# A change to a kernel

A Trainium2 kernel in raw Bass for eight cores. Each change is traced through the code before it is run; then its result is given, and at the end why.

## The inputs

From the reference program:

~~~python
D_MODEL = 1024
BATCH = 8
SEQ = 2048
DEPTH = 1
DEC_BATCH = 128
DEC_SEQ = 1
PAST_LEN = 16384
PAGE_SIZE = 128
POOL_WINDOWS = (2, 4, 8, 16)
N_POOL_GROUPS = len(POOL_WINDOWS)
POOL_WIDTH = D_MODEL // 2
POOL_GROUP = POOL_WIDTH // N_POOL_GROUPS
POOL_STATE = max(POOL_WINDOWS) - 1
GMLP_WIDTH = D_MODEL // 2
N_GMLP_GROUPS = 4
GMLP_GROUP = GMLP_WIDTH // N_GMLP_GROUPS
CHUNK = 128
D_FF = -(-8 * D_MODEL // (3 * 256)) * 256
IN_WIDTH = POOL_WIDTH + 2 * GMLP_WIDTH + 2 * D_MODEL
EPS = 1e-6
kernel_name = "pool_gmlp_gated_hybrid_step"
def setup_inputs(seed: int = 0) -> dict:
    key = jax.random.key(seed)
    ks = jax.random.split(key, 20)
    f32 = jnp.float32
    def nrm(k, shape, scale):
        return jax.random.normal(k, shape, f32) * scale
    def gain(k, shape):
        return 1.0 + 0.02 * jax.random.normal(k, shape, f32)
    return {
        "x_prompt": nrm(ks[0], (BATCH, SEQ, D_MODEL), 1.0),
        "x_sample": nrm(ks[1], (DEC_BATCH, DEC_SEQ, D_MODEL), 1.0),
        "state_pool": nrm(ks[2], (DEPTH, DEC_BATCH, POOL_STATE, POOL_WIDTH), 1.0),
        "w_in": nrm(ks[3], (DEPTH, D_MODEL, IN_WIDTH), D_MODEL ** -0.5),
        "g_mix": gain(ks[4], (DEPTH, D_MODEL)),
        "w_pool": nrm(ks[5], (DEPTH, N_POOL_GROUPS, POOL_GROUP, POOL_GROUP), POOL_GROUP ** -0.5),
        "s_pool": gain(ks[6], (DEPTH, POOL_WIDTH)),
        "w_s": nrm(ks[7], (DEPTH, N_GMLP_GROUPS, CHUNK, CHUNK), CHUNK ** -0.5),
        "b_s": gain(ks[8], (DEPTH, N_GMLP_GROUPS, CHUNK)),
        "g_v": gain(ks[9], (DEPTH, GMLP_WIDTH)),
        "w_pool_out": nrm(ks[10], (DEPTH, POOL_WIDTH, D_MODEL), POOL_WIDTH ** -0.5),
        "w_gmlp_out": nrm(ks[11], (DEPTH, GMLP_WIDTH, D_MODEL), GMLP_WIDTH ** -0.5),
        "w_out": nrm(ks[12], (DEPTH, D_MODEL, D_MODEL), D_MODEL ** -0.5),
        "g_ffn": gain(ks[13], (DEPTH, D_MODEL)),
        "w_gate": nrm(ks[14], (DEPTH, D_MODEL, D_FF), D_MODEL ** -0.5),
        "w_up": nrm(ks[15], (DEPTH, D_MODEL, D_FF), D_MODEL ** -0.5),
        "w_down": nrm(ks[16], (DEPTH, D_FF, D_MODEL), D_FF ** -0.5),
        "g_final": gain(ks[17], (D_MODEL,)),
    }
~~~

## The kernel

This version passes the check below. Parts that the changes do not touch are left out, as marked.

~~~python
import numpy as np
from contextlib import ExitStack
import concourse.bass as bass
import concourse.mybir as mybir
from concourse.bass_utils import run_bass_kernel_spmd
F32 = mybir.dt.float32
BF16 = mybir.dt.bfloat16
AF = mybir.ActivationFunctionType
ALU = mybir.AluOpType
D = 1024
DFF = 2816
NF = DFF // 128
SEQ = 2048
NSMP = 16
NCORES = 8
TPS = 1024
NSUP = SEQ // TPS
TW = TPS + NSMP
EPS = 1e-6
NBANK = 8
NU = 22
UE = 1024
NFT = 6
NHB = 3
NCOL = 96
UNITS = {'v': 4, 'a': 4, 'u': 4, 'po': 4, 'e': 20, 'wo': 8, 'h': 44, 'd': 22}
# ... lines 27 to 31 left out
NUNIT = _n
class Sig:
    def __init__(self, handle, step):
        self.handle = handle
        self.step = step
        self.n = 0
        self.at = {}
    def up(self, key):
        self.n += self.step
        self.at[key] = self.n
        return self.handle, self.step
class Still:
    def __getattr__(self, name):
        return lambda *a, **k: self
class Eng:
    def __init__(self, e, counting):
        self.e = e
        self.counting = counting
        self.past = {}
    def wait_ge(self, sig, key):
        v = sig.at.get(key, 0) if self.counting else sig.at[key]
        if self.past.get(sig, 0) < v:
            self.past[sig] = v
            if not self.counting:
                self.e.wait_ge(sig.handle, v)
def build_nc():
    nc = bass.Bass("TRN2", target_bir_lowering=False)
    def din(name, shape):
        return nc.dram_tensor(name, list(shape), F32, kind="ExternalInput").ap()
    def dout(name, shape):
        return nc.dram_tensor(name, list(shape), F32, kind="ExternalOutput").ap()
# ... lines 63 to 88 left out
    with es:
        def sb(name, shape, dt):
            return es.enter_context(nc.sbuf_tensor(name, list(shape), dt))
        def ps(name, shape, dt):
            return es.enter_context(nc.psum_tensor(name, list(shape), dt))
# ... lines 94 to 96 left out
        AB = sb("AB", [128, 4 * 528], F32)
# ... lines 98 to 103 left out
        MP = sb("MP", [128, 4, D], BF16)
# ... lines 105 to 145 left out
        PS = [ps("ps%d" % i, [128, 512], F32) for i in range(NBANK)]
        PSB = [p[:, :].bitcast(BF16).rearrange("p (k t) -> p k t", k=8) for p in PS]
        sigs = []
        def signal(name, step=1):
            sig = Sig(es.enter_context(nc.semaphore(name)), step)
            sigs.append(sig)
            return sig
# ... lines 153 to 200 left out
        landed_w = [signal("landed_w%d" % i, 16) for i in range(NU)]
        landed_x = [signal("landed_x%d" % i, 16) for i in range(9)]
        landed_xs = [signal("landed_xs%d" % i, 16) for i in range(4)]
        landed_c = {n: signal("landed_" + n, 16) for n in (
# ... lines 205 to 208 left out
        def unit(s, what, i=0):
            if s == 0:
                return UNIT0[what] + i
            return NUNIT + UNIT0[what] + i - (UNITS['po'] if UNIT0[what] > UNIT0['po'] else 0)
        NFETCH = 2 * NUNIT - UNITS['po']
        def unit_source(n):
            m = n if n < NUNIT else n - NUNIT
            return m if n < NUNIT or m < UNIT0['po'] else m + UNITS['po']
        def unit_view(s, what, i, k):
            return ring[:, unit(s, what, i) % NU, :].rearrange("p (k m) -> p k m", k=k)
        def tiles(s):
            return [(i, 128, i * 128) for i in range(8)] + ([(8, NSMP, TPS)] if s == 1 else [])
        def chunks(s):
            if s == 1:
                return [(0, 384, [0, 1, 2]), (384, 384, [3, 4, 5]), (768, 256 + NSMP, [6, 7, 8])]
            return [(0, 512, [0, 1, 2, 3]), (512, 512, [4, 5, 6, 7])]
        def chunk_of(s, t):
            return next(i for i, c in enumerate(chunks(s)) if t in c[2])
        def rows(t):
            return 128 if t < 8 else NSMP
        def wo_order(s):
            ts = tiles(s)
            return ts if s == 0 else ts[:3] + ts[8:] + ts[3:8]
        def down_order(s):
            ts = tiles(s)
            if s == 0:
                return [(h, t) for h in (0, 1) for t in ts]
            return [(0, t) for t in ts[:6] + ts[8:] + ts[6:8]] + [(1, t) for t in ts[8:] + ts[:8]]
        def gate_order(s):
            return [(s, d, ci) for q in range(4) for ci in range(len(chunks(s))) for d in (2 * q, 2 * q + 1)]
        def ffn_order(s):
            groups = [(0, 1, 2, 3)] + [(f, f + 1) for f in range(4, NF, 2)]
            return [(f, ci) for fs in groups for ci in range(len(chunks(s))) for f in fs]
        LASTC = {0: 1, 1: 2}
        def norm_src(key):
            kind, s, t = key
            return xstage[t % 4] if kind == 'm' and s == 1 and t < 8 else xbuf[:rows(t), t, :]
# ... lines 246 to 252 left out
        def col(key):
            k = cols.setdefault(key, len(cols))
            assert k < NCOL
            return slice(k, k + 1)
        def hb_slot(key):
            return hb_of.setdefault(key, len(hb_of) % NHB)
        def ft_slot(key):
            return ft_of.setdefault(key, len(ft_of) % NFT)
        def ps_of(key):
            return PS[bank_of.get(key, 0)]
        def psb_of(key):
            return PSB[bank_of.get(key, 0)]
        def a_buffer(q, g):
            return AB[:, g * 528:(g + 1) * 528] if q < 2 else AB[:, (g % 2) * 1056:(g % 2) * 1056 + 1040]
        def seg_chunks(q):
            return [(0, q)] if q < 2 else [(1, ci) for ci in range(3)]
        def pe_program(pe):
            nbank = [0]
            def bank(key, sig, of):
                b = nbank[0] % NBANK
                nbank[0] += 1
                bank_of[key] = b
                if b in bank_read:
                    pe.wait_ge(*bank_read[b])
                bank_read[b] = (sig, of)
                return b
            def weights(s, what, i, k):
                n = unit(s, what, i)
                pe.wait_ge(landed_w[n % NU], n)
                return unit_view(s, what, i, k)
            bank_read.clear()
            def transposes(key):
                r = rows(key[2])
                b = bank(('tr',) + key, act_hT, key)
                pe.wait_ge(dve_h, key)
                ins = None
                for kc in range(8):
                    ins = pe.e.transpose(out=PSB[b][:, kc, :r], in_=hb[:r, hb_slot(key), kc * 128:(kc + 1) * 128],
                                         identity=ident_b[:r, :r])
                ins.then_inc(*pe_tr.up(key))
            def v_piece(s, t, i):
                if i == 0:
                    bank(('v', s, t), act_gv, (s, t))
                    pe.wait_ge(act_hT, ('m', s, t))
                w = weights(s, 'v', i, 2)
                for k in (0, 1):
                    ins = pe.e.matmul(out=ps_of(('v', s, t))[:, :], lhsT=hT[:, 2 * i + k, t * 128:(t + 1) * 128],
                                      rhs=w[:, k, :], start=(i + k == 0), stop=(2 * i + k == 7))
                if i == 3:
                    ins.then_inc(*pe_v.up((s, t)))
                unit_read[unit(s, 'v', i)] = (pe_v, (s, t))
# ... lines 304 to 313 left out
            def a_piece(s, g, ci, i):
                c0, W, tl = chunks(s)[ci]
                k = (s, g, ci)
                if i == 0:
                    b = bank(('a',) + k, act_a, k if 8 not in tl else (g, 's'))
                    for t in tl:
                        pe.wait_ge(act_hT, ('m', s, t))
                w = weights(s, 'a', i, 2)
                for kk in (0, 1):
                    ins = pe.e.matmul(out=ps_of(('a',) + k)[:, :W], lhsT=w[:, kk, g * 128:(g + 1) * 128],
                                      rhs=hT[:, 2 * i + kk, c0:c0 + W], start=(i + kk == 0), stop=(2 * i + kk == 7))
                if i == 3:
                    ins.then_inc(*pe_a.up(k))
                unit_read[unit(s, 'a', i)] = (pe_a, k)
# ... lines 328 to 353 left out
            def pool_matrix(g):
                pe.wait_ge(dve_c, 'wp')
                w = weights(0, 'po', g, 2)
                for h in (0, 1):
                    b = bank(('mf', g, h), act_mf, (g, h))
                    pe.e.matmul(out=PS[b][:, :], lhsT=wpT_b[:, g, :], rhs=w[:, h, :], start=True, stop=True) \
                        .then_inc(*pe_mf.up((g, h)))
                unit_read[unit(0, 'po', g)] = (pe_mf, (g, 1))
            def npp_rows(g):
                b = bank(('np', g), act_np, g)
                for ci in range(3):
                    pe.wait_ge(act_a, (1, g, ci))
                pe.e.transpose(out=PS[b][:15, 0:128], in_=a_buffer(2, g)[:, TPS + 1:TPS + 16],
                               identity=ident_f[:, :]).then_inc(*pe_np.up(g))
            def smp_sums(g):
                b = bank(('smp', g), dve_smp, g)
                pe.wait_ge(landed_c['stb0'], 0)
                pe.wait_ge(landed_c['stb1'], 0)
                pe.wait_ge(landed_c['sel'], 0)
                for i in (0, 1):
                    ins = pe.e.matmul(out=PS[b][:, 0:NSMP], lhsT=stb[:, i, g * 128:(g + 1) * 128], rhs=sel[:, i, g, :],
                                      start=(i == 0), stop=(i == 1))
                ins.then_inc(*pe_smp.up(g))
# ... lines 377 to 422 left out
                    b = bank(('wo',) + key, dve_xo, key)
                    for d in range(8):
                        pe.wait_ge(dve_m, (s, d, chunk_of(s, t)))
                        w = weights(s, 'wo', 4 * half + d // 2, 2)
                        if t < 8:
                            ins = pe.e.matmul(out=PS[b][:r, :], lhsT=mergedT[:, d, c0:c0 + r], rhs=w[:, d % 2, :],
                                              start=(d == 0), stop=(d == 7))
                        else:
                            ins = pe.e.matmul(out=PS[b][32 * (d % 4):32 * (d % 4) + r, :],
                                              lhsT=mergedT[:, d, c0:c0 + r], rhs=w[:, d % 2, :], start=(d < 4),
                                              stop=(d >= 4), skip_group_check=True, tile_position=(0, 32 * (d % 4)))
                        unit_read[unit(s, 'wo', 4 * half + d // 2)] = (pe_wo, key)
                    ins.then_inc(*pe_wo.up(key))
            def ffn_pair(s, f, ci):
                c0, W, tl = chunks(s)[ci]
                j, o, key = f // 2, (f % 2) * 128, (s, f, ci)
                b = bank(('fg',) + key, act_si, key)
                for t in tl:
                    pe.wait_ge(act_hT, ('f', s, t))
                for i in (0, 1):
                    w = weights(s, 'h', 4 * j + i, 4)
                    for kk in range(4):
                        ins = pe.e.matmul(out=PS[b][:, :W], lhsT=w[:, kk, o:o + 128], rhs=hT[:, 4 * i + kk, c0:c0 + W],
                                          start=(i + kk == 0), stop=(i + kk == 4))
                    unit_read[unit(s, 'h', 4 * j + i)] = (pe_fg, key)
                ins.then_inc(*pe_fg.up(key))
                b = bank(('fu',) + key, dve_ac, key)
                for i in (0, 1):
                    w = weights(s, 'h', 4 * j + 2 + i, 4)
                    for kk in range(4):
                        ins = pe.e.matmul(out=PS[b][:, :W], lhsT=w[:, kk, o:o + 128], rhs=hT[:, 4 * i + kk, c0:c0 + W],
                                          start=(i + kk == 0), stop=(i + kk == 4))
                    unit_read[unit(s, 'h', 4 * j + 2 + i)] = (pe_fu, key)
                ins.then_inc(*pe_fu.up(key))
            def down(s, half, t, r, c0, last):
                key = (s, half, t)
                b = bank(('dn',) + key, dve_xd, key)
                for f in range(NF):
                    pe.wait_ge(dve_ac, (s, f, chunk_of(s, t)))
                    w = weights(s, 'd', 11 * half + f // 2, 2)
                    if t < 8:
                        ins = pe.e.matmul(out=PS[b][:r, :], lhsT=actT[:, f, c0:c0 + r], rhs=w[:, f % 2, :],
                                          start=(f == 0), stop=(f == NF - 1))
                    else:
                        ins = pe.e.matmul(out=PS[b][32 * (f % 4):32 * (f % 4) + r, :], lhsT=actT[:, f, c0:c0 + r],
                                          rhs=w[:, f % 2, :], start=(f < 4), stop=(f >= NF - 4), skip_group_check=True,
                                          tile_position=(0, 32 * (f % 4)))
                    if last and f % 2 == 1 and f < NF - 1:
                        ins.then_inc(*pe_du.up((s, half, f // 2)))
                        unit_read[unit(s, 'd', 11 * half + f // 2)] = (pe_du, (s, half, f // 2))
                ins.then_inc(*pe_dn.up(key))
                if last:
                    unit_read[unit(s, 'd', 11 * half + 10)] = (pe_dn, key)
            pe.wait_ge(dve_c, 'ones')
            pe.wait_ge(landed_c['grow'], 0)
            for h in (0, 1):
                b = bank(('bc', h), dve_c, ('gA', h))
                pe.e.matmul(out=PS[b][:, :], lhsT=ones[0:1, :], rhs=gfin[0:1, h * 512:(h + 1) * 512], start=True,
                            stop=True).then_inc(*pe_bc.up(h))
            pe.wait_ge(dve_c, 'ident')
            for t in range(6):
                transposes(('m', 0, t))
            for i in range(4):
                for t in range(4):
                    v_piece(0, t, i)
                if i == 1:
                    transposes(('m', 0, 6))
            for t in range(4, 8):
                if t == 7:
                    transposes(('m', 0, 7))
                for i in range(4):
                    v_piece(0, t, i)
            for i in range(4):
                for g in range(4):
                    a_piece(0, g, 0, i)
            for g in range(4):
                for i in range(4):
                    a_piece(0, g, 1, i)
            for i in range(4):
                for g in range(4):
                    u_piece(0, g, 0, i)
            for g in range(4):
                spatial(0, g, 0)
            for g in range(4):
                for i in range(4):
                    u_piece(0, g, 1, i)
                spatial(0, g, 1)
            for g in range(4):
                pool_matrix(g)
            for s in range(NSUP):
                if s == 1:
                    for t in range(8):
                        for i in range(4):
                            v_piece(1, t, i)
                    v_decode()
                    for g in range(4):
                        for ci in range(3):
                            for i in range(4):
                                a_piece(1, g, ci, i)
                        smp_sums(g)
                        if g > 0:
                            npp_rows(g - 1)
                    for ci in range(3):
                        for g in range(4):
                            for i in range(4):
                                u_piece(1, g, ci, i)
                            if (ci, g) == (0, 0):
                                b = bank(('nps',), act_np, 'nps')
                                for gg in range(4):
                                    pe.wait_ge(act_a, (gg, 's'))
                                    ins = pe.e.transpose(out=PS[b][:NSMP, gg * 128:(gg + 1) * 128], in_=aTs[:, gg, :],
                                                         identity=ident_f[:, :])
                                ins.then_inc(*pe_np.up('nps'))
                                npp_rows(3)
                            spatial(1, g, ci)
                order = gate_order(s)
                gates(order[0])
                gates(order[1])
                for i, k in enumerate(order):
                    products(k)
                    if i + 2 < len(order):
                        gates(order[i + 2])
                ts = wo_order(s)
                fo = ffn_order(s)
                n = len(ts)
                for i, (t, r, c0) in enumerate(ts):
                    w_out_tile(s, t, r, c0)
                    if i >= 2:
                        transposes(('f', s, ts[i - 2][0]))
                ffn_pair(s, *fo[0])
                transposes(('f', s, ts[n - 2][0]))
                ffn_pair(s, *fo[1])
                transposes(('f', s, ts[n - 1][0]))
                for f, ci in fo[2:]:
                    ffn_pair(s, f, ci)
                for i, (half, (t, r, c0)) in enumerate(down_order(s)):
# ... lines 559 to 561 left out
        def act_program(act):
# ... lines 563 to 566 left out
            def norm_square(key):
                r = rows(key[2])
                hi = hb_slot(key)
                if hi in hb_pe:
                    act.wait_ge(pe_tr, hb_pe[hi])
                hb_pe[hi] = key
                act.wait_ge(dve_c, 'ss')
                act.e.activation(out=hb[:r, hi, :], in_=norm_src(key), func=AF.Square, accum_out=ss[:r, col(key)]) \
                    .then_inc(*act_sq.up(key))
            def y_square(s, half, t):
                key = ('y', s, half, t)
                r = rows(t)
                ji = njunk[0] % 2
                njunk[0] += 1
                if ji in junk_of:
                    act.wait_ge(act_sq, junk_of[ji])
                junk_of[ji] = key
                act.wait_ge(dve_xd, (s, half, t))
                act.e.activation(out=junk[:r, ji, :], in_=xbuf[:r, t, half * 512:(half + 1) * 512], func=AF.Square,
                                 accum_out=ss[:r, col(key)]).then_inc(*act_sq.up(key))
            def hT_copy(key):
                kind, s, t = key
                r = rows(t)
                act.wait_ge(pe_tr, key)
                if kind == 'f':
                    act.wait_ge(pe_gb, (s, 7, LASTC[s]))
                if kind == 'm' and s == 1:
                    act.wait_ge(pe_fu, (0, NF - 1, LASTC[0]))
                act.e.activation(out=hT[:, :, t * 128:t * 128 + r], in_=psb_of(('tr',) + key)[:, :, :r], func=AF.Copy) \
                    .then_inc(*act_hT.up(key))
            def ft_take(key, sig, of):
                fi = ft_slot(key)
                if fi in ft_read:
                    act.wait_ge(*ft_read[fi])
                    ft_wait[key] = ft_read[fi]
                ft_read[fi] = (sig, of)
                return fi
            def v_tile(s, t):
                key = ('v', s, t)
                r = rows(t)
                fi = ft_take(key, dve_v, (s, t) if t < 8 else 'out')
                if t < 8:
                    act.wait_ge(pe_v, (s, t))
                    act.e.activation(out=ft[:, fi, :], in_=ps_of(key)[:, :], func=AF.Gelu_apprx_tanh) \
                        .then_inc(*act_gv.up((s, t)))
                else:
                    act.wait_ge(dve_vd, ('v', 3))
                    act.e.activation(out=ft[:r, fi, :], in_=ft[:r, fi, :], func=AF.Gelu_apprx_tanh) \
                        .then_inc(*act_gv.up((s, t)))
                act.wait_ge(act_gv, (s, t))
                act.wait_ge(dve_c, 'ss')
                if s == 1:
                    act.wait_ge(pe_dn, (0, 1, 7))
                act.e.activation(out=vtok[:r, t, :], in_=ft[:r, fi, :], func=AF.Square, accum_out=ss[:r, col(key)]) \
                    .then_inc(*act_sq.up(key))
            def a_copy(s, g, ci):
                c0, W, tl = chunks(s)[ci]
                act.wait_ge(pe_a, (s, g, ci))
                if s == 0:
                    if ci == 1:
                        act.wait_ge(dve_halo, (0, g))
                    act.e.activation(out=a_buffer(ci, g)[:, 16:528], in_=ps_of(('a', s, g, ci))[:, :], func=AF.Copy) \
                        .then_inc(*act_a.up((s, g, ci)))
                    return
                if g >= 2:
                    act.wait_ge(dve_pool, (2, g - 2))
                    act.wait_ge(pe_np, g - 2)
                else:
                    act.wait_ge(dve_halo, (1, 3))
                    act.wait_ge(dve_h, ('m', 1, 7))
                Wp = min(W, TPS - c0)
                act.e.activation(out=a_buffer(2, g)[:, 16 + c0:16 + c0 + Wp], in_=ps_of(('a', s, g, ci))[:, :Wp],
                                 func=AF.Copy).then_inc(*act_a.up((s, g, ci)))
                if Wp < W:
                    act.e.activation(out=aTs[:, g, :], in_=ps_of(('a', s, g, ci))[:, Wp:W], func=AF.Copy) \
                        .then_inc(*act_a.up((g, 's')))
            def u_gelu(s, g, ci):
                W = chunks(s)[ci][1]
                key = ('u', s, g, ci)
                fi = ft_take(key, dve_sg, (g, 's2') if 8 in chunks(s)[ci][2] else (s, g, ci))
                act.wait_ge(pe_u, (s, g, ci))
                act.e.activation(out=ft[:, fi, :W], in_=ps_of(key)[:, :W], func=AF.Gelu_apprx_tanh) \
                    .then_inc(*act_gu.up((s, g, ci)))
            def npp_copy(g):
                act.wait_ge(pe_np, g)
                act.e.activation(out=nppbuf[:15, g * 128:(g + 1) * 128], in_=ps_of(('np', g))[:15, 0:128],
                                 func=AF.Copy).then_inc(*act_np.up(g))
            act.e.dma_start(out=gfin[0:1, :], in_=g_mix[0:1, :]).then_inc(*landed_c['grow'].up(0))
            act.e.dma_start(out=ident_f[:, :], in_=c_ident[:, :]).then_inc(*landed_c['ident'].up(0))
            def x_square(t):
                act.wait_ge(landed_x[t], 0)
                norm_square(('m', 0, t))
            x_square(0)
            x_square(1)
            x_square(2)
            hT_copy(('m', 0, 0))
            x_square(3)
            hT_copy(('m', 0, 1))
            x_square(4)
            hT_copy(('m', 0, 2))
            x_square(5)
            hT_copy(('m', 0, 3))
            hT_copy(('m', 0, 4))
            hT_copy(('m', 0, 5))
            x_square(6)
            hT_copy(('m', 0, 6))
            v_tile(0, 0)
            v_tile(0, 1)
            x_square(7)
            v_tile(0, 2)
            v_tile(0, 3)
            v_tile(0, 4)
            hT_copy(('m', 0, 7))
            for t in range(5, 8):
                v_tile(0, t)
            for ci in (0, 1):
                for g in range(4):
                    a_copy(0, g, ci)
            for ci in (0, 1):
                for g in range(4):
                    u_gelu(0, g, ci)
            for g in range(4):
                for h in (0, 1):
                    act.wait_ge(pe_mf, (g, h))
                    act.e.activation(out=MP[:, g, h * 512:(h + 1) * 512], in_=ps_of(('mf', g, h))[:, :],
                                     func=AF.Copy).then_inc(*act_mf.up((g, h)))
            for s in range(NSUP):
                if s == 1:
                    for t in range(9):
                        v_tile(1, t)
                    for g in range(4):
                        for ci in range(3):
                            a_copy(1, g, ci)
                        if g > 0:
                            npp_copy(g - 1)
                    for ci in range(3):
                        for g in range(4):
                            u_gelu(1, g, ci)
                            if (ci, g) == (0, 0):
                                act.wait_ge(pe_np, 'nps')
                                act.e.activation(out=npsbuf[:NSMP, :], in_=ps_of(('nps',))[:NSMP, :], func=AF.Copy) \
                                    .then_inc(*act_np.up('nps'))
                                npp_copy(3)
                for k in gate_order(s):
                    W = chunks(s)[k[2]][1]
                    fi = ft_take(('ga',) + k, dve_m, k)
                    act.wait_ge(pe_ga, k)
                    act.e.activation(out=ft[:, fi, :W], in_=ps_of(('ga',) + k)[:, :W], func=AF.Sigmoid) \
                        .then_inc(*act_ga.up(k))
                    fi = ft_take(('gb',) + k, dve_m, k)
                    act.wait_ge(pe_gb, k)
                    act.e.activation(out=ft[:, fi, :W], in_=ps_of(('gb',) + k)[:, :W], func=AF.Sigmoid) \
                        .then_inc(*act_gb.up(k))
                def silu(f, ci):
                    W = chunks(s)[ci][1]
                    key = ('f', s, f, ci)
                    fi = ft_take(key, dve_ac, (s, f, ci))
                    act.wait_ge(pe_fg, (s, f, ci))
                    act.e.activation(out=ft[:, fi, :W], in_=ps_of(('fg', s, f, ci))[:, :W], func=AF.Silu) \
                        .then_inc(*act_si.up((s, f, ci)))
                ts = wo_order(s)
                n = len(ts)
                for i, (t, r, c0) in enumerate(ts):
                    act.wait_ge(dve_xo, (s, t, 1))
                    norm_square(('f', s, t))
                    if i >= 2:
                        hT_copy(('f', s, ts[i - 2][0]))
                fo = ffn_order(s)
                silu(*fo[0])
                hT_copy(('f', s, ts[n - 2][0]))
                silu(*fo[1])
                hT_copy(('f', s, ts[n - 1][0]))
                for f, ci in fo[2:]:
                    silu(f, ci)
                do = down_order(s)
                for i in range(len(do) + 1):
                    if s == 0 and i < 9:
                        if i < 8:
                            act.wait_ge(landed_xs[i % 4], i)
                        else:
                            act.wait_ge(landed_x[8], 0)
                        norm_square(('m', 1, i))
                    if i >= 1:
                        y_square(s, do[i - 1][0], do[i - 1][1][0])
                    if s == 0 and 1 <= i <= 9:
                        hT_copy(('m', 1, i - 1))
        def dve_program(dve):
            hb_pe = {}
            def mean(key, r, width):
                dve.wait_ge(act_sq, key)
                dve.e.tensor_scalar(out=ms[:r, col(key)], in0=ss[:r, col(key)], scalar1=1.0 / width, scalar2=EPS,
                                    op0=ALU.mult, op1=ALU.add).then_inc(*dve_ms.up(key))
            def normed(key):
                kind, s, t = key
                r = rows(t)
                dve.wait_ge(pool_rs, key)
                if key[:2] == ('m', 0):
                    dve.wait_ge(dve_c, ('gA', 1))
                else:
                    dve.wait_ge(landed_c['gA'], {('f', 0): 1, ('m', 1): 2, ('f', 1): 3}[key[:2]])
                dve.e.scalar_tensor_tensor(out=hb[:r, hb_slot(key), :], in0=norm_src(key), scalar=rs[:r, col(key)],
                                           in1=gA[:r, :], op0=ALU.mult, op1=ALU.mult).then_inc(*dve_h.up(key))
            def v_tile(s, t):
                key = ('v', s, t)
                r = rows(t)
                fi = ft_slot(key)
                mean(key, r, 512)
                dve.wait_ge(pool_rs, key)
                if t < 8:
                    dve.e.tensor_scalar(out=vtok[:, t, :], in0=ft[:, fi, :], scalar1=rs[:, col(key)], scalar2=None,
                                        op0=ALU.mult).then_inc(*dve_v.up((s, t)))
                    return
                dve.wait_ge(landed_c['gv16'], 0)
                dve.e.scalar_tensor_tensor(out=vout[:, :], in0=ft[:r, fi, :], scalar=rs[:r, col(key)],
                                           in1=gv16[:, :], op0=ALU.mult, op1=ALU.mult).then_inc(*dve_v.up('out'))
                dve.wait_ge(dve_v, 'out')
                dve.e.tensor_copy(out=vtok[:r, 8, :], in_=vout[:, :]).then_inc(*dve_v.up((s, 8)))
# ... lines 784 to 794 left out
            def window(q, g):
                w = 2 ** (g + 1)
                A = a_buffer(q, g)
                L = 512 if q < 2 else TPS
# ... lines 799 to 852 left out
            def smp(g):
                w = 2 ** (g + 1)
                dve.wait_ge(pe_smp, g)
                dve.wait_ge(act_a, (g, 's'))
                dve.e.scalar_tensor_tensor(out=pooled[:, g, TPS:TW], in0=aTs[:, g, :], scalar=(1.0 / w - 1.0),
                                           in1=ps_of(('smp', g))[:, 0:NSMP], op0=ALU.mult, op1=ALU.add) \
                    .then_inc(*dve_smp.up(g))
# ... lines 860 to 877 left out
                if 8 in tl:
                    dve.wait_ge(pe_sp, (g, 's'))
                    dve.wait_ge(landed_c['w00'], 0)
                    dve.wait_ge(landed_c['b0'], 0)
                    if g:
                        dve.wait_ge(dve_sg, (g - 1, 's2'))
                    dve.e.tensor_scalar(out=stmp[:, :], in0=psb_of(('vd', g))[:, 0, :NSMP],
                                        scalar1=w00rep[:, g:g + 1], scalar2=b0rep[:, g:g + 1],
                                        op0=ALU.mult, op1=ALU.add).then_inc(*dve_sg.up((g, 's1')))
                    dve.wait_ge(dve_sg, (g, 's1'))
                    dve.e.tensor_tensor(out=sgT[:, g, TPS:TW], in0=stmp[:, :], in1=ft[:, fi, Wp:W],
                                        op=ALU.mult).then_inc(*dve_sg.up((g, 's2')))
            def residual(sig, name, key):
                s, t, half = (key[0], key[1], key[2]) if name == 'wo' else (key[0], key[2], key[1])
                r = rows(t)
                xh = xbuf[:r, t, half * 512:(half + 1) * 512]
                bS = ps_of((name,) + key)
                if t < 8:
                    dve.e.tensor_tensor(out=xh, in0=xh, in1=bS[:r, :], op=ALU.add).then_inc(*sig.up(key))
                    return
                for j in range(3):
                    dve.e.tensor_tensor(out=xh, in0=xh, in1=bS[32 * j:32 * j + r, :], op=ALU.add) \
                        .then_inc(*dve_vd.up((name, half, j)))
                    dve.wait_ge(dve_vd, (name, half, j))
                dve.e.tensor_tensor(out=xh, in0=xh, in1=bS[96:96 + r, :], op=ALU.add).then_inc(*sig.up(key))
            def y_mean(s, half, t):
                key = ('y', s, half, t)
                r = rows(t)
                if half == 0:
                    mean(key, r, D)
                    return
                dve.wait_ge(act_sq, key)
                dve.wait_ge(dve_ms, ('y', s, 0, t))
                dve.e.tensor_scalar(out=ms[:r, col(key)], in0=ss[:r, col(key)], scalar1=1.0 / D,
                                    scalar2=ms[:r, col(('y', s, 0, t))], op0=ALU.mult, op1=ALU.add) \
                    .then_inc(*dve_ms.up(key))
            def y_out(s, t):
                r = rows(t)
                rc = rs[:r, col(('y', s, 1, t))]
                dve.wait_ge(pool_rs, ('y', s, 1, t))
                dve.wait_ge(landed_c['gfin'], 0)
                if (s, t) == (1, 7):
                    for h in (0, 1):
                        xh = xbuf[:r, t, h * 512:(h + 1) * 512]
                        dve.e.scalar_tensor_tensor(out=xh, in0=xh, scalar=rc, in1=gfin[:r, h * 512:(h + 1) * 512],
                                                   op0=ALU.mult, op1=ALU.mult).then_inc(*dve_y.up((s, t, h)))
                    return
                dve.e.scalar_tensor_tensor(out=xbuf[:r, t, :], in0=xbuf[:r, t, :], scalar=rc, in1=gfin[:r, :],
                                           op0=ALU.mult, op1=ALU.mult).then_inc(*dve_y.up((s, t)))
            dve.e.memset(ones[:, :], 1.0).then_inc(*dve_c.up('ones'))
            dve.e.memset(ss[:, :], 0.0).then_inc(*dve_c.up('ss'))
            dve.e.memset(mhalf[:, :], -0.5).then_inc(*dve_c.up('mhalf'))
            for g in range(4):
                dve.e.memset(a_buffer(0, g)[:, 0:16], 0.0).then_inc(*dve_ab.up((0, g)))
            for h in (0, 1):
                dve.wait_ge(pe_bc, h)
                dve.e.tensor_copy(out=gA[:, h * 512:(h + 1) * 512], in_=ps_of(('bc', h))[:, :]) \
                    .then_inc(*dve_c.up(('gA', h)))
            dve.wait_ge(landed_c['ident'], 0)
            dve.e.tensor_copy(out=ident_b[:, :], in_=ident_f[:, :]).then_inc(*dve_c.up('ident'))
            for t in range(8):
                mean(('m', 0, t), 128, D)
                normed(('m', 0, t))
            for t in range(8):
                v_tile(0, t)
            dve.wait_ge(landed_c['ws'], 0)
            dve.wait_ge(landed_c['mask'], 0)
            dve.e.tensor_tensor(out=wsT[:, :, :], in0=wsT_f.rearrange("p (g i) -> p g i", g=4),
                                in1=mask_f.rearrange("p (o i) -> p o i", o=1).to_broadcast([128, 4, 128]),
                                op=ALU.mult).then_inc(*dve_c.up('wsT'))
            for g in range(4):
                for _ in window(0, g):
                    pass
            dve.wait_ge(landed_c['wp'], 0)
            dve.wait_ge(landed_c['sp'], 0)
            for g in range(4):
                dve.e.tensor_scalar(out=wpT_b[:, g, :], in0=wpT_f[:, g * 128:(g + 1) * 128], scalar1=spT[:, g:g + 1],
                                    scalar2=None, op0=ALU.mult).then_inc(*dve_c.up('wp'))
            for g in range(4):
                for _ in window(1, g):
                    pass
                gated(0, g, 0)
            for g in range(4):
                gated(0, g, 1)
            for s in range(NSUP):
                if s == 1:
                    for t in range(8):
                        v_tile(1, t)
                    v_decode_sum()
                    late = None
                    for g in range(4):
                        if g >= 2:
                            dve.wait_ge(dve_pool, (2, g - 2))
                            dve.wait_ge(pe_np, g - 2)
                        else:
                            dve.wait_ge(dve_halo, (1, 3))
                        dve.e.tensor_copy(out=a_buffer(2, g)[:, 0:16], in_=halo[:, g, :]).then_inc(*dve_ab.up((2, g)))
                        if g == 0:
                            v_tile(1, 8)
                        if g < 3:
                            for _ in window(2, g):
                                pass
                            smp(g)
                        else:
                            late = window(2, 3)
                    for ci in range(3):
                        for g in range(4):
                            gated(1, g, ci)
                            next(late, None)
                            if (ci, g) == (0, 1):
                                smp(3)
                    for _ in late:
                        pass
                for k in gate_order(s):
                    c0, W, tl = chunks(s)[k[2]]
                    fa, fb = ft_slot(('ga',) + k), ft_slot(('gb',) + k)
                    dve.wait_ge(act_ga, k)
                    dve.wait_ge(pe_p, k)
                    dve.e.tensor_tensor(out=ft[:, fa, :W], in0=ft[:, fa, :W], in1=ps_of(('p',) + k)[:, :W],
                                        op=ALU.mult).then_inc(*dve_p.up(k))
                    dve.wait_ge(act_gb, k)
                    dve.wait_ge(pe_q, k)
                    dve.e.tensor_tensor(out=ft[:, fb, :W], in0=ft[:, fb, :W], in1=ps_of(('q',) + k)[:, :W],
                                        op=ALU.mult).then_inc(*dve_q.up(k))
# ... lines 1002 to 1008 left out
                            dve.wait_ge(stored_o['nps1'], 0)
                            dve.wait_ge(stored_o['npp'], 0)
                    dve.e.tensor_tensor(out=mergedT[:, k[1], c0:c0 + W], in0=ft[:, fa, :W], in1=ft[:, fb, :W],
                                        op=ALU.add).then_inc(*dve_m.up(k))
                ts = wo_order(s)
                n = len(ts)
                for i in range(n + 2):
                    if i < n:
                        t = ts[i][0]
                        for half in (0, 1):
                            dve.wait_ge(landed_x[t], s if t < 8 else 0)
                            dve.wait_ge(pe_wo, (s, t, half))
                            residual(dve_xo, 'wo', (s, t, half))
                    if 1 <= i <= n:
                        normed(('f', s, ts[i - 1][0]))
                    if i < n:
                        mean(('f', s, ts[i][0]), ts[i][1], D)
                for f, ci in ffn_order(s):
                    c0, W, tl = chunks(s)[ci]
                    dve.wait_ge(pe_fu, (s, f, ci))
                    dve.wait_ge(act_si, (s, f, ci))
                    if f == 0:
                        dve.wait_ge(pe_wo, (s, 7, 1))
                    dve.e.tensor_tensor(out=actT[:, f, c0:c0 + W], in0=ft[:, ft_slot(('f', s, f, ci)), :W],
                                        in1=ps_of(('fu', s, f, ci))[:, :W], op=ALU.mult).then_inc(*dve_ac.up((s, f, ci)))
                do = down_order(s)
                for i in range(len(do) + 1):
                    if s == 0 and i < 9:
                        mean(('m', 1, i), rows(i), D)
                    if i < len(do):
                        half, (t, r, c0) = do[i]
                        dve.wait_ge(pe_dn, (s, half, t))
                        dve.wait_ge(dve_xo, (s, t, half))
                        residual(dve_xd, 'dn', (s, half, t))
                    if s == 0 and i < 9:
                        normed(('m', 1, i))
                    if i >= 1:
                        half, (t, r, c0) = do[i - 1]
                        y_mean(s, half, t)
                        if half == 1:
                            y_out(s, t)
        def pool_program(pool):
            nfetch = [0]
            def rstd(key):
                r = rows(key[-1])
                pool.wait_ge(dve_ms, key)
                pool.wait_ge(dve_c, 'mhalf')
                pool.e.tensor_tensor(out=rs[:r, col(key)], in0=ms[:r, col(key)], in1=mhalf[:r, 0:1], op=ALU.pow) \
                    .then_inc(*pool_rs.up(key))
            def fetch(count):
                for _ in range(count):
                    n = nfetch[0]
                    if n == NFETCH:
                        return
                    nfetch[0] += 1
                    if n >= NU:
                        pool.wait_ge(*unit_read.get(n - NU, (pe_v, (0, 0))))
                    pool.e.dma_start(out=ring[:, n % NU, :], in_=wpack[unit_source(n), :, :]) \
                        .then_inc(*landed_w[n % NU].up(n))
            rstd(('m', 0, 0))
            rstd(('m', 0, 1))
            pool.wait_ge(landed_x[3], 0)
            rstd(('m', 0, 2))
            fetch(1)
            rstd(('m', 0, 3))
            fetch(1)
            rstd(('m', 0, 4))
            fetch(1)
            rstd(('m', 0, 5))
            fetch(3)
            rstd(('m', 0, 6))
            fetch(2)
            rstd(('m', 0, 7))
            fetch(2)
            for t in range(8):
                rstd(('v', 0, t))
                fetch(1)
            fetch(NU - nfetch[0])
            for s in range(NSUP):
                if s == 0:
                    fetch(UNITS['v'] + UNITS['a'] + UNITS['u'] + UNITS['po'])
                else:
                    for t in range(8):
                        rstd(('v', 1, t))
                    fetch(UNITS['v'])
                    rstd(('v', 1, 8))
                    fetch(UNITS['a'] + UNITS['u'])
                fetch(UNITS['e'])
                for t, r, c0 in wo_order(s):
                    rstd(('f', s, t))
                fetch(UNITS['wo'] + UNITS['h'])
                for i, (half, (t, r, c0)) in enumerate(down_order(s)):
                    if s == 0 and i < 9:
                        rstd(('m', 1, i))
                    if half == 1:
                        rstd(('y', s, 1, t))
                        if s == 0:
                            fetch(3 if i < 11 else 1)
                fetch(UNITS['d'] - 14)
        def sp_program(sp):
            def xload(s, t):
                src = xp[s * TPS + t * 128:s * TPS + (t + 1) * 128, :] if t < 8 else xs[:, :]
                sp.e.dma_start(out=xbuf[:rows(t), t, :], in_=src).then_inc(*landed_x[t].up(s))
            def stage(t):
                sp.e.dma_start(out=xstage[t % 4], in_=xp[TPS + t * 128:TPS + (t + 1) * 128, :]) \
                    .then_inc(*landed_xs[t % 4].up(t))
            def landed(what, i):
                n = unit(0, what, i)
                sp.wait_ge(landed_w[n % NU], n)
            for t in range(6):
                xload(0, t)
            landed('v', 0)
            xload(0, 6)
            landed('v', 1)
            xload(0, 7)
            landed('a', 0)
            sp.e.dma_start(out=invcnt[:, :, :], in_=c_invcnt.rearrange("p (g t) -> p g t", g=4)) \
                .then_inc(*landed_c['invcnt'].up(0))
            sp.e.dma_start(out=wsT_f, in_=w_sT[:, :]).then_inc(*landed_c['ws'].up(0))
            sp.e.dma_start(out=mask_f, in_=c_mask[:, :]).then_inc(*landed_c['mask'].up(0))
            with nc.allow_non_contiguous_dma(reason="tiny constant"):
                sp.e.dma_start(out=spT[:, :], in_=s_col[:, :]).then_inc(*landed_c['sp'].up(0))
                sp.e.dma_start(out=gvc[:, :], in_=gv_c[:, :]).then_inc(*landed_c['gvc'].up(0))
            landed('u', 0)
            sp.e.dma_start(out=bs_rep[:, :, :].rearrange("p g i -> p (g i)"),
                           in_=b_s[0:1, :].partition_broadcast(128)).then_inc(*landed_c['bs'].up(0))
            sp.e.dma_start(out=wpT_f, in_=w_pT[:, :]).then_inc(*landed_c['wp'].up(0))
            landed('po', 3)
            sp.wait_ge(dve_h, ('m', 0, 7))
            sp.e.dma_start(out=gA[:, :], in_=g_ffn[0:1, :].partition_broadcast(128)).then_inc(*landed_c['gA'].up(1))
            xload(0, 8)
            sp.wait_ge(pe_bc, 1)
            sp.e.dma_start(out=gfin[:, :], in_=g_fin[0:1, :].partition_broadcast(128)).then_inc(*landed_c['gfin'].up(0))
            with nc.allow_non_contiguous_dma(reason="tiny constant"):
                sp.e.dma_start(out=w00rep[:, :], in_=w_00[0:1, :].partition_broadcast(128)) \
                    .then_inc(*landed_c['w00'].up(0))
                sp.e.dma_start(out=b0rep[:, :], in_=b_0[0:1, :].partition_broadcast(128)) \
                    .then_inc(*landed_c['b0'].up(0))
            sp.e.dma_start(out=sel[:, :, :, :], in_=c_sel.rearrange("p (h g t) -> p h g t", h=2, g=4)) \
                .then_inc(*landed_c['sel'].up(0))
            sp.e.dma_start(out=stb[:, 0, :], in_=stp[0:120, :]).then_inc(*landed_c['stb0'].up(0))
            sp.e.dma_start(out=stb[:, 1, :], in_=stp[120:240, :]).then_inc(*landed_c['stb1'].up(0))
            sp.e.dma_start(out=nps[:, 0:14, :], in_=st3[:, 1:15, :]).then_inc(*stored_o['nps0'].up(0))
            sp.wait_ge(dve_halo, (1, 3))
            for t in range(4):
                stage(t)
            sp.wait_ge(dve_h, ('f', 0, 7))
            sp.e.dma_start(out=gA[:, :], in_=g_mix[0:1, :].partition_broadcast(128)).then_inc(*landed_c['gA'].up(2))
            for t in range(4, 8):
                sp.wait_ge(dve_h, ('m', 1, t - 4))
                stage(t)
            sp.wait_ge(dve_h, ('m', 1, 8))
            sp.e.dma_start(out=gA[:, :], in_=g_ffn[0:1, :].partition_broadcast(128)).then_inc(*landed_c['gA'].up(3))
            for t in range(9):
                if t < 8:
                    sp.wait_ge(dve_y, (0, t))
                    sp.e.dma_start(out=yp[t * 128:(t + 1) * 128, :], in_=xbuf[:, t, :]) \
                        .then_inc(*stored_y[t].up((0, t)))
                if t > 0:
                    sp.wait_ge(stored_y[t - 1], (0, t - 1))
                    xload(1, t - 1)
            sp.wait_ge(pe_dn, (0, 1, 7))
            sp.e.dma_start(out=gv16, in_=g_v[0:1, :].partition_broadcast(NSMP)).then_inc(*landed_c['gv16'].up(0))
            sp.wait_ge(dve_v, 'out')
            sp.e.dma_start(out=nvs[:, :], in_=vout).then_inc(*stored_o['nvs'].up(0))
            sp.wait_ge(act_np, 'nps')
            sp.e.dma_start(out=nps[:, 14, :], in_=npsbuf[:NSMP, :]).then_inc(*stored_o['nps1'].up(0))
            sp.wait_ge(act_np, 3)
            sp.e.dma_start(out=npp[:, :], in_=nppbuf[:15, :]).then_inc(*stored_o['npp'].up(0))
            sp.wait_ge(dve_y, (1, 8))
            sp.e.dma_start(out=ys[:, :], in_=xbuf[:NSMP, 8, :]).then_inc(*stored_y[8].up((1, 8)))
            for t in range(7):
                sp.wait_ge(dve_y, (1, t))
                sp.e.dma_start(out=yp[TPS + t * 128:TPS + (t + 1) * 128, :], in_=xbuf[:, t, :]) \
                    .then_inc(*stored_y[t].up((1, t)))
            for h in (0, 1):
# ... lines 1185 to 1203 left out
                def _(e):
                    sp_program(Eng(e, False))
                @block.gpsimd
                def _(e):
                    pool_program(Eng(e, False))
                @block.scalar
                def _(e):
                    act_program(Eng(e, False))
                @block.vector
                def _(e):
                    dve_program(Eng(e, False))
                @block.tensor
                def _(e):
                    pe_program(Eng(e, False))
# ... lines 1218 to 1234 left out
    def rows(w, k0, nk, c0, m):
        w = w[k0 * 128:(k0 + nk) * 128, c0:c0 + m].reshape(nk, 128, m)
        return w.transpose(1, 0, 2).reshape(128, nk * m)
# ... lines 1238 to 1253 left out
_NC_CACHE = {}
# ... lines 1255 to 1292 left out
~~~

## The check

Each version is built for the chip and then run in the instruction-level simulator with its race detector on. The run must end, and the outputs must be finite and agree with the reference within bounds. A version can fail by a data race, a semaphore race, a deadlock, NaN or inf, wrong values, a read of memory that it has not written, or a refusal by the build. The simulator fills memory that was never written with NaN and refuses most reads of bytes that still belong to an earlier tile.

## Change 1, to the kernel above

~~~diff
--- before.py
+++ after.py
@@ -480,21 +480,17 @@
                 pe.e.matmul(out=PS[b][:, :], lhsT=ones[0:1, :], rhs=gfin[0:1, h * 512:(h + 1) * 512], start=True,
                             stop=True).then_inc(*pe_bc.up(h))
             pe.wait_ge(dve_c, 'ident')
-            for t in range(6):
+            for t in range(4):
                 transposes(('m', 0, t))
             for i in range(4):
                 for t in range(4):
                     v_piece(0, t, i)
-                if i == 1:
-                    transposes(('m', 0, 6))
-            for t in range(4, 8):
-                if t == 7:
-                    transposes(('m', 0, 7))
-                for i in range(4):
-                    v_piece(0, t, i)
             for i in range(4):
                 for g in range(4):
                     a_piece(0, g, 0, i)
+                transposes(('m', 0, 4 + i))
+                for k in range(4):
+                    v_piece(0, 4 + i, k)
             for g in range(4):
                 for i in range(4):
                     a_piece(0, g, 1, i)
@@ -662,22 +658,17 @@
             hT_copy(('m', 0, 0))
             x_square(3)
             hT_copy(('m', 0, 1))
+            hT_copy(('m', 0, 2))
+            hT_copy(('m', 0, 3))
             x_square(4)
-            hT_copy(('m', 0, 2))
+            for t in range(4):
+                v_tile(0, t)
             x_square(5)
-            hT_copy(('m', 0, 3))
-            hT_copy(('m', 0, 4))
-            hT_copy(('m', 0, 5))
             x_square(6)
-            hT_copy(('m', 0, 6))
-            v_tile(0, 0)
-            v_tile(0, 1)
-            x_square(7)
-            v_tile(0, 2)
-            v_tile(0, 3)
-            v_tile(0, 4)
-            hT_copy(('m', 0, 7))
-            for t in range(5, 8):
+            for t in range(4, 8):
+                hT_copy(('m', 0, t))
+                if t == 4:
+                    x_square(7)
                 v_tile(0, t)
             for ci in (0, 1):
                 for g in range(4):
@@ -935,10 +926,17 @@
                     .then_inc(*dve_c.up(('gA', h)))
             dve.wait_ge(landed_c['ident'], 0)
             dve.e.tensor_copy(out=ident_b[:, :], in_=ident_f[:, :]).then_inc(*dve_c.up('ident'))
-            for t in range(8):
+            for t in range(4):
                 mean(('m', 0, t), 128, D)
                 normed(('m', 0, t))
-            for t in range(8):
+            mean(('m', 0, 4), 128, D)
+            normed(('m', 0, 4))
+            for t in range(4):
+                v_tile(0, t)
+                if t < 3:
+                    mean(('m', 0, 5 + t), 128, D)
+                    normed(('m', 0, 5 + t))
+            for t in range(4, 8):
                 v_tile(0, t)
             dve.wait_ge(landed_c['ws'], 0)
             dve.wait_ge(landed_c['mask'], 0)
@@ -1066,21 +1064,21 @@
                     pool.e.dma_start(out=ring[:, n % NU, :], in_=wpack[unit_source(n), :, :]) \
                         .then_inc(*landed_w[n % NU].up(n))
             rstd(('m', 0, 0))
+            fetch(1)
             rstd(('m', 0, 1))
-            pool.wait_ge(landed_x[3], 0)
+            fetch(1)
             rstd(('m', 0, 2))
             fetch(1)
             rstd(('m', 0, 3))
-            fetch(1)
+            fetch(4)
             rstd(('m', 0, 4))
             fetch(1)
-            rstd(('m', 0, 5))
-            fetch(3)
-            rstd(('m', 0, 6))
-            fetch(2)
-            rstd(('m', 0, 7))
-            fetch(2)
-            for t in range(8):
+            for t in range(4):
+                rstd(('v', 0, t))
+                if t < 3:
+                    rstd(('m', 0, 5 + t))
+                fetch(1)
+            for t in range(4, 8):
                 rstd(('v', 0, t))
                 fetch(1)
             fetch(NU - nfetch[0])
@@ -1115,13 +1113,17 @@
             def landed(what, i):
                 n = unit(0, what, i)
                 sp.wait_ge(landed_w[n % NU], n)
-            for t in range(6):
+            for t in range(4):
                 xload(0, t)
-            landed('v', 0)
+            landed('v', 1)
+            xload(0, 4)
+            landed('v', 2)
+            xload(0, 5)
+            landed('v', 3)
             xload(0, 6)
-            landed('v', 1)
+            landed('a', 0)
             xload(0, 7)
-            landed('a', 0)
+            landed('a', 1)
             sp.e.dma_start(out=invcnt[:, :, :], in_=c_invcnt.rearrange("p (g t) -> p g t", g=4)) \
                 .then_inc(*landed_c['invcnt'].up(0))
             sp.e.dma_start(out=wsT_f, in_=w_sT[:, :]).then_inc(*landed_c['ws'].up(0))
~~~

### Trace

1. The diff, hunk by hunk.
 - PE: four leading transposes instead of six; `transposes(('m', 0, 4 + i))` and the four `v_piece(0, 4 + i, k)` move inside the `a_piece(0, g, 0, i)` loop. Touches the PSUM bank rotation, `hT`, `hb`, ring units v and a, `pe_tr`, `pe_v`, `pe_a`.
 - Activation: `hT_copy` and `x_square` reordered around `v_tile`. Touches `hb`, `hT`, `ft`, `vtok`, `act_sq`, `act_hT`, `act_gv`.
 - DVE: means and norms 5 to 7 interleaved with `v_tile(0, 0..2)`. Touches `ms`, `hb`, `vtok`, `dve_ms`, `dve_h`, `dve_v`.
 - Pool: `rstd` and `fetch` reordered; the wait on `landed_x[3]` removed.
 - SP: x tiles 4 to 7 are loaded behind `landed('v', 1..3)` and `landed('a', 0)`, the constants behind `landed('a', 1)`. Touches `xbuf`, `landed_x`.

2. Slots of `hb`. `len(hb_of) % NHB` with NHB = 3 gives m0..m7 slots 0,1,2,0,1,2,0,1, because every program still meets the keys in ascending order. `norm_square` waits `pe_tr` of the slot's previous key: x3 on m0, x4 on m1, x5 on m2, x6 on m3, x7 on m4. Activation issues x7 after `hT_copy(('m', 0, 4))`, which itself waits `pe_tr` m4, so that wait is met by then. `normed` follows `mean`'s wait on `act_sq`, by way of `pool_rs`. The slots hold.

3. Do the Pool and SP programs starve one another? Pool fetches 1, 1, 1 and then 4 units after rstd m0 to m3, so units 0 to 6 are issued without any tile from 4 on. The unit dictionary starts with v and a of four units each; the line that computes UNIT0 is left out, but in that order v1 to v3 are units 1 to 3, a0 is 4 and a1 is 5. x4 waits on unit 1, x5 on 2, x6 on 3, x7 on 4, all among those seven. `rstd(m4)` comes afterwards. No cycle lies here. The removed `landed_x[3]` wait guards no operand of `rstd`, which reads `ms` and `mhalf` under waits of their own.

4. DVE and Pool order: m0..m4, v0, m5, v1, m6, v2, m7, v3, then v4..v7. Pool's order is m0..m4, v0, m5, v1, m6, v2, m7, v3, and so on, the same. Activation does v0..v3 before x5; its `ft` slots for those are 0 to 3 on first use, so no wait on DVE arises. x5 and x6 then follow. DVE's m5 after v0 only waits for Activation to get through v3 and x5, which it can, given PE's v0..v3. That closes.

5. Bank rotation, `b = nbank[0] % NBANK` with NBANK = 8, `nbank` starting at 0. Count in PE program order:
 - bc0 bank 0, bc1 bank 1.
 - tr m0..m3: banks 2, 3, 4, 5.
 - v0..v3 (taken at i == 0): banks 6, 7, 0, 1. Banks 0 and 1 wait for `dve_c` ('gA', 1), since `bank_read` holds `(dve_c, ('gA', h))`. Met by DVE's early copies.
 - a(0,g,0) for g = 0..3 at i = 0: banks 2, 3, 4, 5. Each waits on `act_hT` of m0..m3, which Activation gives before `v_tile(0, 0)`. `bank_read[2]` becomes `(act_a, (0, 0, 0))`, and banks 3 to 5 likewise hold g = 1 to 3.

6. Loop trip i = 0 after the a pieces: tr m4 takes bank 6 and waits `act_gv` (0,0); v4 takes bank 7 and waits `act_gv` (0,1), then `act_hT` m4. Activation supplies those: v0..v3 finish, x5 and x6 follow, then `hT_copy` m4. From PE, x6 needs `pe_tr` m3 only. The trip completes.
 Trip i = 1: a pieces i = 1 take no bank. tr m5 takes bank 0 and waits `act_gv` (0,2); v5 takes bank 1 and waits `act_gv` (0,3). tr m5 needs `dve_h` m5, available from step 4. `act_hT` m5 follows x7 and v4 on Activation. The trip completes.

7. Trip i = 2: the four a pieces with i = 2 are issued, then `transposes(('m', 0, 6))` calls `bank`. The count is 2 + 4 + 4 + 4 + 2 + 2 = 18, and 18 % 8 = 2. Is bank 2 free? `if b in bank_read: pe.wait_ge(*bank_read[b])` yields a wait on `act_a` for key (0, 0, 0). In `a_piece`, only `if i == 3: ins.then_inc(*pe_a.up(k))` signals the accumulated result, and i = 3 comes in the next trip of the same PE stream, after this wait.

8. Can `act_a` rise another way? `a_copy(0, 0, 0)` is the first increment of `act_a`, so the value awaited is 1 with step 1, and nothing earlier in the stream has raised `past` for it; the wait is emitted. `a_copy` starts with `act.wait_ge(pe_a, (s, g, ci))`, and it stands on Activation after `v_tile(0, 7)`. Activation is itself held sooner: `hT_copy(('m', 0, 6))` waits `pe_tr` m6, the very transposes PE has not issued. So PE waits for Activation and Activation waits for PE.

9. Does the count depend on the left-out lines? The initial order is printed: bc, transposes, v, a. Even with another starting offset, from a(0,0,0) the next seven banks go to a g = 1..3, tr m4, v4, tr m5 and v5, and the eighth to tr m6, which lands on a(0,0,0)'s bank. The offset is immaterial. In the old order the chunk 0 a pieces ran all four i with no other bank taken in between, so each group closed before its bank was asked for again.

10. Does the build catch the order or change it? `Eng.wait_ge` reads `sig.at[key]` in the emitting pass; the key exists because `act_program` contains that increment, so no key error arises from it. The wait sits in PE's instruction stream, and the wait is a program-order stop for the transposes and for the i = 3 a pieces behind it.

11. Other places, briefly. `ft` slots: v6 would take slot 0 and wait `dve_v` (0,0), which is met. `hT` columns of m4..m7 are disjoint from columns 0..511 that the a pieces of chunk 0 read, so copying them meanwhile touches nothing in use. Had the bank wait been missing, tr m6 would have overwritten a partial sum; the wait prevents that overwrite and stalls instead.

12. Weighing: the memory orderings before the stall are covered by waits, and no new operand shape or dtype appears. The bank request in trip i = 2 is unsatisfiable on every schedule: bank 2 cannot be read out until i = 3, which lies behind the request. The forecast is that PE stops at the bank wait for tr m6, Activation at `hT_copy` m6, and the run never ends.

Verdict before the run: it deadlocks (chance of passing: 2 in 100).

### Result

The version deadlocked.

~~~text
DeadlockException: Deadlock detected!
simulate(): machine quiescent with 5 timeline(s) still parked — deadlock:
  Core 0: PE waits for ACT, ACT waits for PE.
  Core 0: PE is stuck at I-3299 (EventSemaphore, just before kernel.py:290): act_a (Sem121) is 0 and must be >= 1. ACT I-700 (Activation, kernel.py:624) would add 1, but comes 15 instructions after I-685, where ACT is stuck; 23 more instructions would add to it.
  Core 0: ACT is stuck at I-685 (EventSemaphore, just before kernel.py:591): pe_tr (Sem101) is 6 and must be >= 7. PE I-3308 (Matmult, kernel.py:290) would add 1, but comes 9 instructions after I-3299, where PE is stuck; 27 more instructions would add to it.
  Core 0: PL is stuck at I-214 (EventSemaphore, just before kernel.py:1054): dve_ms (Sem129) is 14 and must be >= 15. DVE I-1688 (TensorScalarPtr, kernel.py:748) would add 1, but comes 1 instruction after I-1687, where DVE is stuck; 70 more instructions would add to it.
  Core 0: SP is stuck at I-67 (EventSemaphore, just before kernel.py:1140): landed_w15 (Sem163) is 0 and must be >= 16. PL I-219 (DMACopy, kernel.py:1064) would add 16, but comes 5 instructions after I-214, where PL is stuck; 9 more instructions would add to it.
  Core 0: DVE is stuck at I-1687 (EventSemaphore, just before kernel.py:748): act_sq (Sem118) is 14 and must be >= 15. ACT I-691 (Activation, kernel.py:616) would add 1, but comes 6 instructions after I-685, where ACT is stuck; 70 more instructions would add to it.
~~~

## Trying a fix

Steps 7 and 8 found it: PE wants `act_a` at 1 for bank 2 before m6's transposes, ACT wants `pe_tr` at 7 from them. The fix closes the chunk 0 groups before m6 and puts their `a_copy` calls before `hT_copy` of m6; closing the groups alone leaves the cycle.

~~~diff
--- before.py
+++ after.py
@@ -489,7 +489,8 @@
                 for g in range(4):
                     a_piece(0, g, 0, i)
-                transposes(('m', 0, 4 + i))
-                for k in range(4):
-                    v_piece(0, 4 + i, k)
+                for t in ((4,), (5,), (), (6, 7))[i]:
+                    transposes(('m', 0, t))
+                    for k in range(4):
+                        v_piece(0, t, k)
             for g in range(4):
                 for i in range(4):
@@ -671,7 +672,9 @@
                     x_square(7)
                 v_tile(0, t)
-            for ci in (0, 1):
-                for g in range(4):
-                    a_copy(0, g, ci)
+                if t == 5:
+                    for g in range(4):
+                        a_copy(0, g, 0)
+            for g in range(4):
+                a_copy(0, g, 1)
             for ci in (0, 1):
                 for g in range(4):
~~~

PE finishes all four a groups with tiles 4 and 5 between their pieces; ACT empties banks 2 to 5 after `v_tile(0, 5)`, so m6, v6, m7 and v7 can take them. The total of 22 banks before chunk 1 is unchanged, and unit 7 needs only m4's `rstd`. The new risk is the earlier write to `AB`, should a left-out view share it; its `tensor` is declared alone and its heads are set early, so that weighs little. Chance of passing: 90 in 100.

The patched version passed the check.

The pass confirms the bank count and the order on both queues. It does not prove that each hunk is needed, since neither was run alone, nor show a chip's behaviour, as the patched version was not run on one. The patch cures the fault. On PE it moves tile 6 from between the i = 2 and i = 3 pieces to after them; tile 7 stood after the i = 3 pieces in change 1 already. ACT now copies chunk 0 before tile 6. The `AB` risk rested on left-out lines, and the race detector found none.

## Why change 1 failed

A bank request waits for the read-out by the bank's last user. The rule comes from the code, `pe.wait_ge(*bank_read[b])` in `bank`. In the passing kernel the chunk 0 a pieces ran all four i with no other bank request between, and no request came back to their banks before ACT could reach `a_copy`. The waits are real instructions on in-order queues, so a chip would likely hang too (not run).

The trace in hindsight. The forecast was right, by the right cause. Steps 7 and 8 decided it, and the message shows the same pair of waits.

Step 5 is false in "Banks 0 and 1 wait for `dve_c` ('gA', 1)": bank 0's record is ('gA', 0), bank 1's ('gA', 1), and PE has already waited for 'ident', a later `dve_c` count, so `Eng.wait_ge` emits neither. The result does not depend on it.

The result supports step 4: `dve_ms` 14 and `act_sq` 14 mean every mean and square through v5 was done. Step 3's unit order rested on a left-out line; the message's `landed_w15` fits `landed('po', 3)` as unit 15. The patched version leaves the Pool, SP and DVE hunks of the change as they were and ends, which supports steps 3 and 4 further.

To carry over. When work that takes banks from a rotation is interleaved into an open accumulation, count the requests between a group's first and last piece against the number of banks, and check that the engine that reads the group out can reach that read first.
